# A change to a kernel

A Trainium2 kernel in raw Bass. Each change is traced through the code before it is run; then its result is given, and at the end why.

## The inputs

From the reference program:

~~~python
D_MODEL = 1024
BATCH = 1
SEQ = 128
DEPTH = 2
DEC_BATCH = 1
DEC_SEQ = 256
PAST_LEN = 128
GRID_W = 64
A_HEADS = 4
A_DH = 64
A_DV = 128
B_HEADS = 8
B_DH = 64
NA_ROWS = 8
NA_COLS = 16
C_HEADS = 4
C_DK = 64
C_DV = 128
RET_CHUNK = 128
N_BRANCH = 3
N_EXPERTS = 16
EXPERT_FF = 1024
EC_FACTOR = 2
ROPE_BASE = 10000.0
EPS = 1e-6
Q_BLOCK = 128
NEG_INF = -1e30
A_QK = A_HEADS * 2 * A_DH
A_V = A_HEADS * A_DV
B_W = B_HEADS * B_DH
C_QK = C_HEADS * C_DK
C_V = C_HEADS * C_DV
D_IN = 2 * A_QK + A_V + 3 * B_W + 2 * C_QK + 2 * C_V + N_BRANCH * D_MODEL
kernel_name = 'hybrid_diffusion_trunk_step'
~~~

The reference program's inputs, by name, type and shape:

~~~text
x_prompt: float32 [1, 128, 1024]
x_sample: float32 [1, 256, 1024]
cache_a_k: float32 [1, 2, 128, 4, 2, 64]
cache_a_v: float32 [1, 2, 128, 4, 128]
cache_b_k: float32 [1, 2, 128, 8, 64]
cache_b_v: float32 [1, 2, 128, 8, 64]
state_c_fwd: float32 [1, 2, 4, 64, 128]
state_c_bwd: float32 [1, 2, 4, 64, 128]
c: float32 [1, 1024]
c_ctx: float32 [1024]
w_mod: float32 [2, 1024, 6144]
b_mod: float32 [2, 6144]
norm_mix: float32 [2, 1024]
norm_ffn: float32 [2, 1024]
w_in: float32 [2, 1024, 7680]
diff_lambda: float32 [2, 4, 64]
diff_norm: float32 [2, 512]
na_rpb: float32 [2, 8, 15, 31]
ret_decay: float32 [2, 2, 4]
ret_norm: float32 [2, 512]
w_proj_a: float32 [2, 512, 1024]
w_proj_b: float32 [2, 512, 1024]
w_proj_c: float32 [2, 512, 1024]
w_out: float32 [2, 1024, 1024]
w_router: float32 [2, 1024, 16]
w_exp_gate: float32 [2, 16, 1024, 1024]
w_exp_up: float32 [2, 16, 1024, 1024]
w_exp_down: float32 [2, 16, 1024, 1024]
norm_final: float32 [1024]
~~~

## The kernel

This version passes the check below. Parts that the changes do not touch are left out, as marked.

~~~python
import math
from contextlib import ExitStack
import numpy as np
import concourse.bass as bass
from concourse import mybir
F32 = mybir.dt.float32
ALU = mybir.AluOpType
ACT = mybir.ActivationFunctionType
AX_X = mybir.AxisListType.X
P = 128
D = 1024
KD = D // P
NBLK = 3
T = NBLK * P
CTX = slice(0, P)
LAT = slice(P, T)
DEPTH = 2
GRID_W = 64
HEADS_A = 4
HEADS_B = 8
HEADS_C = 4
RPB_ROWS, RPB_COLS = 15, 31
NE = 16
CAP_CTX = 2 * P // NE
CAP_LAT = 2 * (T - P) // NE
HALF = P // 2
QUAD = 4
QUADS = NE // QUAD
SLOTS = 32
ROWS = CAP_LAT + CAP_CTX
EPS = 1e-6
SCALE = 64 ** -0.5
NEG = -1e30
SLAB = 512
# ... lines 35 to 42 stand in the diff
for _name, _width in (("ident", P), ("ones", P), ("eps", 1), ("one", 1), ("rot", P), ("cos", 2 * P), ("sin", 2 * P),
                      ("below", P), ("above", P), ("is_below", P), ("is_above", P),
                      ("since", P), ("until", P), ("k_until", 1), ("k_since", 1),
                      ("slot", SLOTS), ("window", GRID_W), ("gather_experts", NE)):
# ... lines 47 to 91 left out
    layer = np.zeros((DEPTH, 2), np.float32)
    for l in range(DEPTH):
        lam_init = 0.8 - 0.6 * math.exp(-0.3 * l)
        layer[l] = lam_init, 1.0 - lam_init
    return t, layer
def build(nc, x_in, cvec, cache_kT, cache_v, state_in_dram, w_mod, layer_vectors, layer_scalars,
# ... lines 98 to 102 left out
    with ctx:
# ... lines 104 to 109 left out
        modT_all = sb("modT", [P, DEPTH, 48, 2])
        mod_columns = sb("mod_columns", [P, 12 * 32])
        scale_mix_all = sb("scale_mix", [P, DEPTH, KD, 2])
# ... lines 113 to 115 left out
        square_mem = sb("square", [P, T + SLAB])
        square = square_mem[:, 0:2 * T].rearrange("p (u t) -> p u t", u=2)
        rs = sb("rs", [P, T])
        tmp = sb("tmp", [P, 2, T])
# ... lines 120 to 124 left out
        probsT = wide_cols[:, KD * T + 2048 + 4 * T:KD * T + 2048 + 8 * T].rearrange("p (a b t) -> p a b t", a=2, b=2)
# ... lines 126 to 147 left out
        def c_(name):
            a, b = CONST_AT[name]
            return const[:, a:b]
        ident = c_("ident")
        ones = c_("ones")
# ... lines 153 to 155 left out
        v_rows = dense[:, 24 * T:24 * T + 9 * SLAB].rearrange("p (m b e) -> p m b e", m=3, b=NBLK)
# ... lines 157 to 161 left out
        bias = [bias0, bias1]
# ... lines 163 to 166 left out
        kc_cols = kcT[:].rearrange("p c t -> p (c t)")
# ... lines 168 to 172 left out
        sum_sq = tmp[:, 0, :]
        h_rows = hT[:].rearrange("p k t -> p (k t)").rearrange("p (b d) -> p b d", b=NBLK)
# ... lines 175 to 187 left out
        xgT_by_slot = xgT[:, 0:KD * QUAD * ROWS].rearrange("p (k s) -> p k s", s=ROWS)
        assert 4096 + KD * QUAD * ROWS + 16 == DENSE - 8192
        pick = tmp[:, 0, :].rearrange("p (b e s) -> p b e s", b=NBLK, e=QUAD)
# ... lines 191 to 200 left out
        left = square[:, 0, :]
        chosen = square[:, 1, :]
        place = tmp[:, 0, :]
        psum = ctx.enter_context(nc.psum_tensor("psum", [P, 8, SLAB], F32))
        Z = [0, 1]
        S = [2, 3]
        TR = [4, 7]
        O = [5, 6]
        H_BANKS = Z + S + O
        XG = [Z[0], Z[1], O[0]]
        SC = [Z[0], Z[1], O[0], O[1]]
        def sem(name, per_layer=0):
            s = ctx.enter_context(nc.semaphore(name))
            counts.append((s, per_layer))
            return s
        counts = []
        def from_layer(layer):
            def at(s, n):
                return layer * [k for other, k in counts if other is s][0] + n
            return at
        slab_in = [sem(f"slab_in{i}") for i in range(RING)]
        slab_rest = [sem(f"slab_rest{i}") for i in range(RING)]
        expert_in = [sem(f"expert_in{i}") for i in range(EXPERT_BUFFERS)]
        chain_in = [sem(f"chain_in{i}") for i in range(CHAIN_MODS)]
# ... lines 225 to 227 left out
        const_in_sb = sem("const_in_sb")
# ... lines 229 to 234 left out
        z_full = sem("z_full")
        z_read = sem("z_read")
# ... lines 237 to 255 left out
        nsum = sem("nsum", 2)
        rs_ready = sem("rs_ready", 2)
        mod1_ready = sem("mod1_ready", 1)
        mod2_ready = sem("mod2_ready", 1)
        mod3_ready = sem("mod3_ready", 1)
        norm_mul = sem("norm_mul", 2 * KD)
        h_act = sem("h_act", KD)
        h_dve = sem("h_dve", KD)
        rot_full = sem("rot_full", 8)
        rope_done = sem("rope_done", 8)
        ko_st = sem("ko_st", 32)
        v_stored = sem("v_stored", 32)
        bias_ready = sem("bias_ready", 2)
        s_full = sem("s_full", 24)
# ... lines 270 to 313 left out
        hr_tr = sem("hr_tr", 2 * NBLK)
        hr_ev = sem("hr_ev", 2 * NBLK)
        rows_zero = sem("rows_zero", 3)
# ... lines 317 to 325 stand in the diff
        pgT_read = sem("pgT_read", QUADS)
        gate_h = sem("gate_h", 2 * NE)
        up_h = sem("up_h", 2 * NE)
        silu_ready = sem("silu_ready", NE)
        hid_ready = sem("hid_ready", NE)
        down_full = sem("down_full", 2 * NE)
        down_act = sem("down_act", NE)
        down_dve = sem("down_dve", NE)
        sc_full = sem("sc_full", KD * QUADS)
        sc_read = sem("sc_read", KD * QUADS)
        V, A_, G, M = nc.vector, nc.scalar, nc.gpsimd, nc.tensor
        def chain(eng, s):
# ... lines 338 to 344 left out
        def transpose(out, in_):
            n = in_.shape[0]
            return M.matmul(out, in_, ident[0:n, 0:n], start=True, stop=True, is_transpose=True)
        UNITS = 12
        A_STEPS = UNITS + 2
        Z_FIRST = 11
# ... lines 351 to 354 left out
                    + [(6, j, "T") for j in range(4)] + [(7, j, "rows") for j in range(NBLK)]
                    + [(8, j, "T") for j in range(4)])
# ... lines 357 to 376 stand in the diff
            for n in range(1, len(m)):
                steps += [("modT",) + m[n - 1], ("mod",) + m[n]]
            return steps + [("modT",) + m[-1]]
        CHAIN_FILL = [chain_fill(l) for l in range(DEPTH)]
        FILL = [x for l in range(DEPTH) for x in START_FILL[l] + [("z", l, g) for g in range(Z_FIRST)]
                + [y for step in A_FILL[l] + B_FILL[l] for y in step] + CHAIN_FILL[l]]
# ... lines 383 to 388 stand in the diff
                return kc_cols[:, (j % 2) * SLAB:(j % 2 + 1) * SLAB]
            if j in START_MODS[l]:
                return probsT.rearrange("p a b t -> p (a b t)")[:, (j % 2) * SLAB:(j % 2 + 1) * SLAB]
            return (square, tmp)[j % 2].rearrange("p u t -> p (u t)")[:, 0:SLAB]
        def mod_parts(j):
            return mod_columns[:, 32 * j:32 * j + 32]
        SLABS = [[("mod", j) for j in START_MODS[l]] + [("w_in", j) for j in range(9)] + [("mod", j) for j in DENSE_MODS[l]]
                 + [x for b in range(3) for x in (("w_in", 9 + 2 * b), ("branch", b), ("w_in", 10 + 2 * b))] + [("w_out", 0), ("w_out", 1)]
                 for l in range(DEPTH)]
        def landed(l, n):
            before = sum(len([m for m in range(len(SLABS[k])) if m % RING == n % RING]) for k in range(l))
            return 16 * (before + n // RING + 1)
# ... lines 401 to 451 left out
        with nc.Block() as block:
            @block.sync
            def _(sp):
                def load_slab(layer, n):
                    to, of = slab_into(layer, n), slab_source(layer, n)
                    half = to.shape[1] // 2
# ... lines 458 to 466 left out
                for layer in range(DEPTH):
# ... lines 468 to 472 left out
                    EARLY = 3
                    def buffer_free(i):
# ... lines 475 to 483 left out
                        else:
                            wait_slab_free(sp, layer, SLABS[layer].index(FREED_LAST[(3, 5, 6, 7).index(i)]))
                    first_w_in = len(START_MODS[layer])
                    early_at = [SLABS[layer].index(x) for x in (("w_in", 13), ("branch", 2), ("w_in", 14))]
                    for n in range(first_w_in if layer == 0 else 0, len(SLABS[layer])):
                        if n == (first_w_in + 1 if layer == 0 else RING):
                            if layer == 0:
                                sp.dma_start(const[:, CONST_HEAD:], const_in[:, CONST_HEAD:]).then_inc(const_in_sb, 16)
                                sp.dma_start(final_gain[:], norm_final).then_inc(const_in_sb, 16)
                            else:
                                sp.wait_ge(chunk_ready, layer)
                                sp.wait_ge(sc_full, layer * KD * QUADS)
                            sp.dma_start(layer_rows[:], bass.AP(layer_scalars.tensor, layer_scalars.offset + layer * 266, [[0, P], [1, 266]])).then_inc(small_in, 16)
                            sp.dma_start(kcT[:], cache_kT[layer]).then_inc(keys_in, 16)
                        if n == first_w_in + 3:
# ... lines 499 to 501 left out
                            for b in range(2):
                                sp.dma_start(bias[b], rpb_bias[layer, b]).then_inc(bias_in, 16)
# ... lines 504 to 506 left out
                        if n >= RING:
                            wait_slab_free(sp, layer, n - RING)
                        else:
                            signal, count = expert_used(layer - 1, last_in_buffer(ring_position(layer - 1, n % RING)))
                            sp.wait_ge(signal, count)
                        load_slab(layer, n)
# ... lines 513 to 519 stand in the diff
                        elif i < EXPERT_BUFFERS:
                            buffer_free(i)
                        else:
                            signal, count = expert_used(layer, i - EXPERT_BUFFERS)
# ... lines 524 to 532 left out
            def _(pool):
                link = chain(pool, pool_link)
                pool.wait_ge(const_in_sb, 32)
                for layer in range(DEPTH):
# ... lines 537 to 543 left out
                    for b in bias:
                        rows = b.rearrange("p h (r c) -> p (h r) c", c=GRID_W)
                        G.tensor_tensor(rows, rows, c_("window").unsqueeze(1).to_broadcast([P, 32, GRID_W]), ALU.add).then_inc(bias_ready, 1)
# ... lines 547 to 552 left out
                    G.memset(xgT[:, KD * QUAD * ROWS:KD * QUAD * ROWS + 16], 0.0).then_inc(rows_zero, 1)
            @block.tensor
            def _(pe):
                pe.wait_ge(c_ready, 1)
# ... lines 557 to 573 stand in the diff
                    def mod_slab(l, j):
                        f = f_of("mod", l, j)
                        if (l, j) in CHAIN[layer]:
                            c = CHAIN[layer].index((l, j))
                            pe.wait_ge(chain_in[c], 16 * (layer + 1))
# ... lines 579 to 585 stand in the diff
                            for q in range(4):
                                k = 4 * half + q
                                last = M.matmul(psum[32 * q:32 * q + 32, bank, :], silu_c[:, k, :], w[:, k, :],
                                                start=half == 0, stop=half == 1)
                        last.then_inc(z_full, 1)
                    def mod_transposed(l, j):
# ... lines 592 to 598 stand in the diff
                        n = SLABS[l].index(("w_in", slab))
                        f = f_of("z", l, g)
                        if j == 0:
                            first_half_here(n)
                        bank = bank_free(f)
                        cols = slice(j * P, (j + 1) * P)
                        for k in range(KD):
# ... lines 606 to 611 left out
                            else:
                                last = M.matmul(psum[:, bank, :], hT[:, k, cols], ring[:, n % RING, k, :], start=k == 0, stop=k == KD - 1)
                        last.then_inc(z_full, 1)
                    def a_norm(l, t):
                        f = f_of("norm", l, t)
                        pe.wait_ge(a_sq, at(a_sq, t + 1))
                        M.matmul(psum[:, bank_free(f), 0:T], ones, square[:, t % 2, :], start=True, stop=True).then_inc(z_full, 1)
# ... lines 619 to 624 stand in the diff
                        M.matmul(psum[:, S[c % 2], 0:2 * P], c_("rot"), zT[:, ROTATED[c], LAT], start=True, stop=True).then_inc(rot_full, 1)
                    def fill(step):
                        for kind, l, i in step:
# ... lines 628 to 640 stand in the diff
                            rotated(g - 2)
                    pe.wait_ge(keys_in, at(keys_in, 16))
                    pe.wait_ge(rope_done, at(rope_done, 8))
                    pe.wait_ge(values_in, at(values_in, 16))
                    def scores(n):
                        mixer, u = divmod(n, UNITS)
# ... lines 647 to 659 left out
                    def probs_transposed(n):
                        mixer, u = divmod(n, UNITS)
# ... lines 662 to 671 left out
                    def values(n):
                        mixer, u = divmod(n, UNITS)
# ... lines 674 to 738 left out
                    def c_att(h):
                        c, i = divmod(h, 2)
                        part = slice(64 * i, 64 * i + 64)
# ... lines 742 to 747 left out
                    def c_out(h):
                        c, i = divmod(h, 2)
                        part = slice(64 * i, 64 * i + 64)
# ... lines 751 to 829 left out
                    pe.wait_ge(z_read, f_of(*CHAIN_FILL[layer][2]) + 1)
# ... lines 831 to 841 left out
                    for b in range(NBLK):
                        last = transpose(psum[:, TR[0], b * NE:(b + 1) * NE], place[0:NE, b * P:(b + 1) * P])
                    last.then_inc(slots_tr, 1)
                    pe.wait_ge(hr_ev, at(hr_ev, 2 * NBLK))
                    def gather(quad):
                        pe.wait_ge(pick_ready, at(pick_ready, quad + 1))
                        if quad == 0:
# ... lines 849 to 869 stand in the diff
                                    last = M.matmul(psum[HALF * half:HALF * (half + 1), bank, :], lhsT(k),
                                                    w[:, kk, half * SLAB:(half + 1) * SLAB], start=k == 0, stop=k == KD - 1)
                            last.then_inc(signal, 1)
                    def gathered_chunk(expert):
                        def chunk(k):
                            at = (k * QUAD + expert % QUAD) * ROWS
# ... lines 876 to 884 stand in the diff
                    def up_product(expert):
                        if expert >= 1:
                            pe.wait_ge(hid_ready, at(hid_ready, expert))
                        product(expert, 2, S[1], up_h, gathered_chunk(expert))
                    def hidden_transposed(expert):
                        pe.wait_ge(hid_ready, at(hid_ready, expert + 1))
                        if expert >= 1:
                            pe.wait_ge(ht_read, at(ht_read, expert))
# ... lines 893 to 895 left out
                    def down_product(expert):
                        pe.wait_ge(ht_read, at(ht_read, expert + 1))
                        if expert >= 1:
                            pe.wait_ge(down_act, at(down_act, expert))
                            pe.wait_ge(down_dve, at(down_dve, expert))
                        product(expert, 4, TR[1], down_full, lambda k: hidT[:, k % 4, k // 4, :])
                    def picks_transposed(quad):
                        pe.wait_ge(pick_g_ready, at(pick_g_ready, quad + 1))
                        if quad >= 1:
                            pe.wait_ge(sc_read, at(sc_read, KD * quad))
# ... lines 906 to 908 left out
                    def scatter(quad):
                        pe.wait_ge(down_act, at(down_act, QUAD * (quad + 1)))
                        pe.wait_ge(down_dve, at(down_dve, QUAD * (quad + 1)))
# ... lines 912 to 918 stand in the diff
                            if n >= 4:
                                pe.wait_ge(sc_read, at(sc_read, KD * quad + n - 3))
                            cols = slice((n % 4) * P, (n % 4 + 1) * P)
                            M.matmul(psum[:, SC[n % 4], CTX], out_ctx[n // 4][:, cols], pick_gT[:, CTX], start=True, stop=True)
                            M.matmul(psum[:, SC[n % 4], LAT], out_lat[n // 4][:, cols], pick_gT[:, LAT], start=True, stop=True).then_inc(sc_full, 1)
# ... lines 924 to 929 left out
                    for e in range(NE):
# ... lines 931 to 942 left out
                        if e + 1 < NE:
                            up_product(e + 1)
# ... lines 945 to 953 stand in the diff
                def squares(layer, mixer):
                    at = from_layer(layer)
                    first = mixer * KD
                    for k in range(KD):
                        if mixer:
                            sc.wait_ge(w_read, at(w_read, k + 1))
                        elif layer:
                            sc.wait_ge(sc_read, at(sc_read, 0) - KD + k + 1)
                        if first + k >= 2:
                            sc.wait_ge(sq_used, at(sq_used, first + k - 1))
                        A_.activation(square[:, k % 2, :], xT[:, k, :], ACT.Square).then_inc(sq_ready, 1)
# ... lines 965 to 970 left out
                for layer in range(DEPTH):
                    at = from_layer(layer)
                    modT, scale_mix, scale_ffn = modT_all[:, layer], scale_mix_all[:, layer], scale_ffn_all[:, layer]
                    def inverse_rms(bank, n):
                        sc.wait_ge(nsum, at(nsum, n))
                        link(A_.activation(rs[:], psum[:, bank, 0:T], ACT.Ln, scale=1.0 / D, bias=c_("eps")))
                        A_.activation(rs[:], rs[:], ACT.Exp, scale=-0.5).then_inc(rs_ready, 1)
                    def modulate(mixer, scale, shift):
                        for k in range(KD):
                            if k not in DVE_MODULATES[mixer]:
                                sc.wait_ge(norm_mul, at(norm_mul, mixer * KD + k + 1))
                                for g, cols in enumerate((CTX, LAT)):
                                    last = A_.activation(hT[:, k, cols], hT[:, k, cols], ACT.Identity,
                                                         bias=modT[:, shift + k, g:g + 1], scale=scale[:, k, g:g + 1])
                                last.then_inc(h_act, 1)
                    def read_mod(l, j):
                        f = f_of("mod", l, j)
# ... lines 988 to 999 stand in the diff
                        f = f_of("z", l, g)
# ... lines 1001 to 1007 stand in the diff
                            A_.activation(zT[:, chunk, :], psum[:, Z[f % 2], 0:T], ACT.Copy, scale=s).then_inc(z_read, 1)
                    def read_norm(l, t):
                        f = f_of("norm", l, t)
# ... lines 1011 to 1013 left out
                        A_.activation(tmp[:, t % 2, :], psum[:, Z[f % 2], 0:T], ACT.Ln, scale=1.0 / P, bias=c_("eps")).then_inc(z_read, 1)
                        sc.wait_ge(z_read, f + 1)
                        A_.activation(tmp[:, t % 2, :], tmp[:, t % 2, :], ACT.Exp, scale=-0.5).then_inc(nrs, 1)
                    def read(step):
                        for kind, l, i in step:
# ... lines 1019 to 1029 stand in the diff
                    A_.activation(lamb[:, 2:4], lamb[:, 0:2], ACT.Exp).then_inc(lam_exp, 1)
                    sc.wait_ge(abs_ready, at(abs_ready, 1))
                    link(A_.activation(decay_t[:, 1], decay_t[:, 0], ACT.Exp, scale=-1.0))
                    A_.activation(decay_t[:, 2], decay_t[:, 1], ACT.Ln, bias=c_("one")).then_inc(ln_ready, 1)
# ... lines 1034 to 1038 left out
                    for d, (row, col) in enumerate((("since", "k_until"), ("until", "k_since"))):
                        for c in range(2):
                            for i in range(2):
                                part = slice(64 * i, 64 * i + 64)
# ... lines 1043 to 1045 left out
                    for i in range(2):
                        part = slice(64 * i, 64 * i + 64)
# ... lines 1048 to 1052 left out
                    sc.wait_ge(z_read, f_of("z", layer, 10) + 1)
                    sc.dma_start(new_av[layer], v_rows[:, 0, 0, :]).then_inc(v_stored, 16)
                    sc.dma_start(new_ak[layer], zT[:, AK:AK + 4, CTX]).then_inc(ko_st, 16)
                    def exps(n):
                        mixer, u = divmod(n, UNITS)
# ... lines 1058 to 1063 left out
                        for i in range(2):
                            dst = probs[:, n % 2, i, 0:keys]
                            last = A_.activation(dst, psum[:, S[i], 0:keys] if own else dst, ACT.Exp,
                                                 bias=small[:, n % 2, i:i + 1], scale=SCALE if own else 1.0,
# ... lines 1068 to 1075 left out
                    def read_o(n):
                        mixer, u = divmod(n, UNITS)
# ... lines 1078 to 1114 left out
                    for m in range(3 * KD):
# ... lines 1116 to 1119 left out
                        if 3 <= m <= HEADS_C + 2:
# ... lines 1121 to 1124 left out
                            A_.activation(c_rs[:, h % 2, :], psum[:, TR[1], 0:T], ACT.Ln, scale=1.0 / P, bias=c_("eps")).then_inc(crs, 1)
                            sc.wait_ge(crs, at(crs, h + 1))
                            A_.activation(c_rs[:, h % 2, :], c_rs[:, h % 2, :], ACT.Exp, scale=-0.5).then_inc(crs_read, 1)
                        if 1 <= m <= HEADS_C:
# ... lines 1129 to 1132 left out
                            A_.activation(c_raw[:, h % 2, :], psum[:, O[h % 2], 0:T], ACT.Copy).then_inc(co_read, 1)
# ... lines 1134 to 1136 left out
                        A_.activation(gate_e[m % 2], psum[:, Z[1], 0:T], ACT.Exp, scale=-1.0).then_inc(gate_exp, 1)
# ... lines 1138 to 1145 left out
                    for n in range(2 * NBLK):
                        A_.activation(h_rows[:, n // 2, (n % 2) * 512:(n % 2 + 1) * 512], psum[:, H_BANKS[n], :], ACT.Copy).then_inc(hr_ev, 1)
                    read(CHAIN_FILL[layer][3:6])
                    sc.wait_ge(stored, at(stored, 32))
# ... lines 1150 to 1156 stand in the diff
                        sc.wait_ge(gate_h, at(gate_h, 2 * expert + 2))
                        if expert >= 1:
                            sc.wait_ge(hid_ready, at(hid_ready, expert))
                        A_.activation(act, psum[:, S[0], :], ACT.Silu).then_inc(silu_ready, 1)
                    late = CHAIN_FILL[layer][6:]
                    read_gathered(0)
                    silu(0)
                    read(late[0:3])
                    for e in range(NE):
# ... lines 1166 to 1173 stand in the diff
                        A_.activation(hidT.rearrange("p q h s -> p (q h s)"), psum[:, TR[0], :], ACT.Copy).then_inc(ht_read, 1)
                        if e == 0:
                            read(late[5:])
                        if nth == 2 and quad + 1 < QUADS:
                            read_gathered(quad + 1)
                        sc.wait_ge(down_full, at(down_full, 2 * e + 2))
# ... lines 1180 to 1188 stand in the diff
                then = chain(dve, dve_link)
                steps = [0, 0]
                def add_square(layer, mixer, k):
                    at = from_layer(layer)
                    first = mixer * KD
                    dve.wait_ge(sq_ready, at(sq_ready, first + k + 1))
                    if k:
                        dve.wait_ge(sq_used, at(sq_used, first + k))
                        V.tensor_tensor(sum_sq, sum_sq, square[:, k % 2, :], ALU.add).then_inc(sq_used, 1)
                    else:
                        V.tensor_copy(sum_sq, square[:, 0, :]).then_inc(sq_used, 1)
                def finish_mods(l, first, last):
                    dve.wait_ge(vec_in, 16)
                    dve.wait_ge(z_read, f_of("modT", l, last) + 1)
                    cols = slice(4 * first, 4 * (last + 1))
                    n = 4 * (last + 1 - first)
                    of = mod_columns[:, 32 * first:32 * (last + 1)].rearrange("p (c q g) -> p c g q", q=4, g=2)
                    then(V.reduce_sum(modT_all[:, l, cols, :], of, axis=AX_X))
                    then(V.tensor_tensor(modT_all[:, l, cols, :], modT_all[:, l, cols, :],
                                         vecT_all[:, l, cols].unsqueeze(2).to_broadcast([P, n, 2]), ALU.add))
                def finish_scale(l, out, rows, gain):
                    return V.scalar_tensor_tensor(out=out[:, l], in0=modT_all[:, l, rows, :], scalar=1.0,
                                                  in1=vecT_all[:, l, gain].unsqueeze(2).to_broadcast([P, KD, 2]), op0=ALU.add, op1=ALU.mult)
# ... lines 1212 to 1215 left out
                for layer in range(DEPTH):
                    at = from_layer(layer)
                    modT, scale_mix, scale_ffn, vecT = modT_all[:, layer], scale_mix_all[:, layer], scale_ffn_all[:, layer], vecT_all[:, layer]
                    def normed(mixer, is_modulated, scale, shift):
                        dve.wait_ge(rs_ready, at(rs_ready, 1 + mixer))
                        for k in range(KD):
                            V.tensor_tensor(hT[:, k, :], xT[:, k, :], rs[:], ALU.mult).then_inc(norm_mul, 1)
                        is_modulated()
                        for k in DVE_MODULATES[mixer]:
                            dve.wait_ge(norm_mul, at(norm_mul, mixer * KD + k + 1))
                            for g, cols in enumerate((CTX, LAT)):
                                last = V.tensor_scalar(hT[:, k, cols], hT[:, k, cols], scale[:, k, g:g + 1], modT[:, shift + k, g:g + 1],
# ... lines 1228 to 1236 stand in the diff
                        dve.wait_ge(const_in_sb, 32)
                    dve.wait_ge(small_in, at(small_in, 16))
                    dve.wait_ge(norm_mul, at(norm_mul, KD))
                    pairs = lam_rows.rearrange("p (a i) d -> p a i d", i=2)
                    prod = rs[:, 0:P].rearrange("p (a d) -> p a d", a=2)
# ... lines 1242 to 1253 left out
                    for c in range(8):
# ... lines 1255 to 1259 left out
                        V.tensor_tensor(zT[:, ROTATED[c], LAT], zT[:, ROTATED[c], LAT], tmp[:, c % 2, 0:2 * P], ALU.add).then_inc(rope_done, 1)
                    def row_max(n):
                        mixer, u = divmod(n, UNITS)
# ... lines 1263 to 1280 left out
                    def normalise(n):
                        mixer, u = divmod(n, UNITS)
# ... lines 1283 to 1398 left out
                    def then_of(part, ins):
                        steps[part] += 1
                        ins.then_inc(top_link[part], 1)
                    def wait_for(part):
                        if steps[part]:
                            dve.wait_ge(top_link[part], steps[part])
                    for r in range(CAP_LAT // 8):
                        for part, (cols, cap) in enumerate(parts):
                            if r < cap // 8:
                                wait_for(part)
                                then_of(part, V.max(best[rows, 8 * part:8 * part + 8], left[rows, cols]))
                        for part, (cols, cap) in enumerate(parts):
                            if r < cap // 8:
                                wait_for(part)
                                then_of(part, V.match_replace(left[rows, cols], best[rows, 8 * part:8 * part + 8], left[rows, cols], -1.0))
                    for part, (cols, cap) in enumerate(parts):
                        wait_for(part)
                        then_of(part, V.tensor_scalar(chosen[rows, cols], left[rows, cols], 0.0, None, ALU.is_lt))
                    for part, (cols, cap) in enumerate(parts):
                        wait_for(part)
                        then_of(part, V.tensor_tensor_scan(place[rows, cols], chosen[rows, cols], chosen[rows, cols], 0.0, ALU.add, ALU.max))
                    for part, (cols, cap) in enumerate(parts):
                        wait_for(part)
                        V.tensor_tensor(place[rows, cols], place[rows, cols], chosen[rows, cols], ALU.mult).then_inc(slots_ready, 1)
                    dve.wait_ge(slots_tr, at(slots_tr, 1))
                    V.tensor_copy(slot_of, psum[:, TR[0], 0:NBLK * NE].rearrange("p (b e) -> p b e", b=NBLK)).then_inc(slots_ev, 1)
                    dve.wait_ge(slots_ev, at(slots_ev, 1))
                    dve.wait_ge(rows_zero, at(rows_zero, 3))
                    def choose(quad):
# ... lines 1428 to 1442 stand in the diff
                        if expert >= 1:
                            dve.wait_ge(ht_full, at(ht_full, expert))
                        V.tensor_tensor(hid, act, psum[:, S[1], :], ALU.mult).then_inc(hid_ready, 1)
                    def residual(quad):
                        for n in range(KD):
# ... lines 1448 to 1451 left out
                            last.then_inc(sc_read, 1)
# ... lines 1453 to 1457 left out
                    for e in range(NE):
                        quad, nth = divmod(e, QUAD)
# ... lines 1460 to 1469 stand in the diff
                            if quad + 1 < QUADS:
                                choose(quad + 1)
                        if e + 1 < NE:
                            gated(e + 1)
                        if nth == 2 and quad + 1 < QUADS:
# ... lines 1475 to 1490 left out
def kernel(**inputs):
# ... lines 1492 to 1507 left out
    bias = _np.zeros((DEPTH, 2, P, HEADS_B, 4, GRID_W), _np.float32)
# ... lines 1509 to 1553 left out
~~~

## The check

Each version is built for the chip and then run in the instruction-level simulator with its race detector on. The run must end, and the outputs must be finite and agree with the reference within bounds. A version can fail by a data race, a semaphore race, a deadlock, NaN or inf, wrong values, a read of memory that it has not written, or a refusal by the build. The simulator fills memory that was never written with NaN and refuses most reads of bytes that still belong to an earlier tile. The race detector takes semaphore waits and drains, with what follows from them, as order. Queue order serves between TensorE's matmuls and transposes, except in the row-tile case below; on another engine it does not order a compute instruction's write after an earlier compute instruction's read, whatever the distance. It also counts as data races, when nothing orders them, two engines on one PSUM bank and 32-partition quadrant, reads included; two matmuls from different row tiles of one tiling mode into one bank and quadrant; and two Pool instructions in which different Q7 cores both read or both write the same 16 partitions, the cores being counted from each operand's start partition. A wait on an engine's compute instruction covers its earlier compute instructions. Most reads of SBUF or PSUM bytes last written under another tensor's name are refused, padding included.

## Change 1, to the kernel above

~~~diff
--- before.py
+++ after.py
@@ -35,8 +35,8 @@
 RING = 4
 EXPERT_SLABS = 6
 EXPERT_BUFFERS = 9
-CHAIN_MODS = 6
-DVE_MODULATES = ((0, 2, 3, 5, 6), (2, 4, 7))
+CHAIN_MODS = 3
+DVE_MODULATES = ((6, 7), (6, 7))
 DENSE = 3 * KD * SLAB + 1552
 CONST_AT = {}
 _at = 0
@@ -317,9 +317,9 @@
         cg_exp = sem("cg_exp", 1)
         pick_ready = sem("pick_ready", QUADS)
         pick_g_ready = sem("pick_g_ready", QUADS)
-        xg_full = sem("xg_full", 3 * QUADS)
+        xg_full = sem("xg_full", 4 * QUADS)
         xg_act = sem("xg_act", 2 * QUADS)
-        xg_dve = sem("xg_dve", QUADS)
+        xg_dve = sem("xg_dve", 2 * QUADS)
         ht_full = sem("ht_full", NE)
         ht_read = sem("ht_read", NE)
         pgT_full = sem("pgT_full", QUADS)
@@ -357,20 +357,22 @@
         EXPERT_ORDER = ([(0, s) for s in range(4)]
                         + [x for e in range(NE) for x in [(e + 1, s) for s in range(4) if e + 1 < NE] + [(e, 4), (e, 5)]])
         assert len(EXPERT_ORDER) == NE * EXPERT_SLABS
-        START_MODS = [[0, 1, 2, 3], [4, 5]]
-        DENSE_MODS = [[4, 5, 6, 7, 8, 9], [6, 7, 8, 9]]
-        CHAIN = [[(0, 10), (0, 11), (1, 0), (1, 1), (1, 2), (1, 3)], [(1, 10), (1, 11)]]
+        START_MODS = [[0, 1, 2, 3], [2, 3]]
+        DENSE_MODS = [[4, 5, 6, 7, 8, 9, 11], [4, 5, 6, 7, 8, 9]]
+        CHAIN = [[(0, 10), (1, 0), (1, 1)], [(1, 10), (1, 11)]]
         START_FILL = [[("mod", 0, 0), ("mod", 0, 1), ("modT", 0, 0), ("mod", 0, 2), ("modT", 0, 1), ("mod", 0, 3), ("modT", 0, 2), ("modT", 0, 3)],
-                      [("mod", 1, 4), ("mod", 1, 5), ("modT", 1, 4), ("modT", 1, 5)]]
+                      [("mod", 1, 2), ("modT", 1, 2), ("mod", 1, 3), ("modT", 1, 3)]]
         A_FILL = [[[("z", l, Z_FIRST + t)] for t in range(14)] for l in range(DEPTH)]
         def dense_mods(l):
             m = DENSE_MODS[l]
             steps = [[("mod", l, m[0]), ("mod", l, m[1])]]
             for n in range(1, len(m)):
                 steps.append([("modT", l, m[n - 1])] + ([("mod", l, m[n + 1])] if n + 1 < len(m) else [("modT", l, m[n])]))
-            return steps + [[]] * (6 - len(steps))
-        B_FILL = [[[("norm", l, t), ("z", l, 25 + t)] for t in range(4)] + [[("z", l, 25 + t)] for t in range(4, 8)] + dense_mods(l)
+            return [[]] * (A_STEPS - 7 - len(steps)) + steps
+        B_FILL = [[[("norm", l, t), ("z", l, 25 + t)] for t in range(4)] + [[("z", l, 25 + t)] for t in range(4, 7)]
+                  + [([("z", l, 32)] if t == 0 else []) + step for t, step in enumerate(dense_mods(l))]
                   for l in range(DEPTH)]
+        assert all(len(steps) == A_STEPS for steps in B_FILL)
         def chain_fill(l):
             m = CHAIN[l]
             steps = [("mod",) + m[0]]
@@ -383,6 +385,8 @@
         def f_of(kind, l, i):
             return FILL.index((kind, l, i))
         DENSE_FILLERS = [f_of("mod", l, 10) for l in range(DEPTH)]
+        def filler_bank(f):
+            return (S if FILL[f] in START_FILL[1] else Z)[f % 2]
         ALL_FILLERS = [f_of(*CHAIN_FILL[l][-1]) + 1 for l in range(DEPTH)]
         def mod_rows(l, j):
             if (l, j) in CHAIN[0] + CHAIN[1]:
@@ -513,7 +517,7 @@
                     for c, (l, j) in enumerate(CHAIN[layer]):
                         buffer_free(CHAIN_AT[c])
                         sp.dma_start(whole_slab(BUFFERS[layer][CHAIN_AT[c]]), w_mod[l, j]).then_inc(chain_in[c], 16)
-                    for i in range(EARLY, NE * EXPERT_SLABS):
+                    for i in [6, 3, 7, 8, 4, 5] + list(range(EXPERT_BUFFERS, NE * EXPERT_SLABS)):
                         if i in CHAIN_AT[0:len(CHAIN[layer])]:
                             l, j = CHAIN[layer][CHAIN_AT.index(i)]
                             sp.wait_ge(z_full, f_of("mod", l, j) + 1)
@@ -557,17 +561,17 @@
                 pe.wait_ge(head_in, 16)
                 for layer in range(DEPTH):
                     at = from_layer(layer)
-                    def first_half_here(n):
-                        pe.wait_ge(slab_in[n % RING], landed(layer, n))
-                    def second_half_here(n):
-                        pe.wait_ge(slab_rest[n % RING], landed(layer, n))
-                    def slab_here(n):
-                        first_half_here(n)
-                        second_half_here(n)
+                    def first_half_here(n, l=layer):
+                        pe.wait_ge(slab_in[n % RING], landed(l, n))
+                    def second_half_here(n, l=layer):
+                        pe.wait_ge(slab_rest[n % RING], landed(l, n))
+                    def slab_here(n, l=layer):
+                        first_half_here(n, l)
+                        second_half_here(n, l)
                     def bank_free(f):
                         if f >= 2:
                             pe.wait_ge(z_read, f - 1)
-                        return Z[f % 2]
+                        return filler_bank(f)
                     def norm_sum(bank, n):
                         pe.wait_ge(sq_used, at(sq_used, n))
                         M.matmul(psum[:, bank, 0:T], ones, sum_sq, start=True, stop=True).then_inc(nsum, 1)
@@ -579,7 +583,7 @@
                             w = whole_slab(BUFFERS[layer][CHAIN_AT[c]])
                         else:
                             n = SLABS[l].index(("mod", j))
-                            slab_here(n)
+                            slab_here(n, l)
                             w = ring[:, n % RING]
                         bank = bank_free(f)
                         for half in range(2):
@@ -592,7 +596,7 @@
                         f = f_of("modT", l, j)
                         pe.wait_ge(z_read, max(f_of("mod", l, j) + 1, f - 1))
                         for c in range(4):
-                            last = transpose(psum[:, Z[f % 2], c * P:(c + 1) * P], mod_rows(l, j)[:, c * P:(c + 1) * P])
+                            last = transpose(psum[:, filler_bank(f), c * P:(c + 1) * P], mod_rows(l, j)[:, c * P:(c + 1) * P])
                         last.then_inc(z_full, 1)
                     def z_group(l, g):
                         slab, j, kind = Z_GROUPS[g]
@@ -619,6 +623,7 @@
                     def rotated(c):
                         pe.wait_ge(z_read, f_of("z", layer, c) + 1)
                         if c == 0:
+                            pe.wait_ge(const_in_sb, 32)
                             pe.wait_ge(rs_ready, at(rs_ready, 1))
                         if c >= 2:
                             pe.wait_ge(rope_done, at(rope_done, c - 1))
@@ -628,13 +633,12 @@
                             {"mod": mod_slab, "modT": mod_transposed, "z": z_group, "norm": a_norm}[kind](l, i)
                     if layer == 0:
                         fill(START_FILL[0][:3])
-                        norm_sum(S[0], KD)
+                        norm_sum(TR[0], KD)
                         fill(START_FILL[0][3:])
-                        pe.wait_ge(const_in_sb, 32)
                     else:
-                        pe.wait_ge(sc_read, at(sc_read, 0) - 2)
-                        fill(START_FILL[layer])
-                        norm_sum(S[0], KD)
+                        fill(START_FILL[layer][1:3])
+                        norm_sum(TR[0], KD)
+                        fill(START_FILL[layer][3:])
                     for g in range(Z_FIRST):
                         z_group(layer, g)
                         if g >= 2 and g - 2 < 8:
@@ -849,21 +853,25 @@
                             pe.wait_ge(z_read, f_of(*CHAIN_FILL[layer][0:6][-1]) + 1)
                         if quad >= 2:
                             pe.wait_ge(sc_read, at(sc_read, KD * (quad - 1)))
-                        for k in range(KD):
-                            for b in (1, 2):
-                                last = M.matmul(psum[:, XG[k // 4], (k % 4) * P:(k % 4 + 1) * P], h_rows[:, b, k * P:(k + 1) * P],
-                                                pick[:, b].rearrange("p e s -> p (e s)"), start=b == 1, stop=b == 2)
-                            if k % 4 == 3:
-                                last.then_inc(xg_full, 1)
-                        for k in range(KD):
-                            last = M.matmul(psum[:, XG[2], k * HALF:(k + 1) * HALF], h_rows[:, 0, k * P:(k + 1) * P],
-                                            pick[:, 0, :, 0:CAP_CTX], start=True, stop=True)
-                        last.then_inc(xg_full, 1)
+                        for half in range(2):
+                            chunks = range(4 * half, 4 * half + 4)
+                            for k in chunks:
+                                for b in (1, 2):
+                                    last = M.matmul(psum[:, XG[half], (k % 4) * P:(k % 4 + 1) * P], h_rows[:, b, k * P:(k + 1) * P],
+                                                    pick[:, b].rearrange("p e s -> p (e s)"), start=b == 1, stop=b == 2)
+                            last.then_inc(xg_full, 1)
+                            for k in chunks:
+                                last = M.matmul(psum[:, XG[2], k * HALF:(k + 1) * HALF], h_rows[:, 0, k * P:(k + 1) * P],
+                                                pick[:, 0, :, 0:CAP_CTX], start=True, stop=True)
+                            last.then_inc(xg_full, 1)
                     def product(expert, s0, bank, signal, lhsT):
                         for s in (s0, s0 + 1):
                             i = EXPERT_ORDER.index((expert, s))
                             w = BUFFERS[layer][i % EXPERT_BUFFERS]
                             pe.wait_ge(expert_in[i % EXPERT_BUFFERS], expert_landed(layer, i))
+                            if expert % QUAD == 0 and s < 2:
+                                pe.wait_ge(xg_act, at(xg_act, 2 * (expert // QUAD) + s + 1))
+                                pe.wait_ge(xg_dve, at(xg_dve, 2 * (expert // QUAD) + s + 1))
                             for kk in range(KD // 2):
                                 k = (s % 2) * (KD // 2) + kk
                                 for half in range(2):
@@ -876,9 +884,6 @@
                             return xgT[:, at:at + HALF]
                         return chunk
                     def gate_product(expert):
-                        if expert % QUAD == 0:
-                            pe.wait_ge(xg_act, at(xg_act, 2 * (expert // QUAD + 1)))
-                            pe.wait_ge(xg_dve, at(xg_dve, expert // QUAD + 1))
                         if expert >= 1:
                             pe.wait_ge(silu_ready, at(silu_ready, expert))
                         product(expert, 0, S[0], gate_h, gathered_chunk(expert))
@@ -912,7 +917,7 @@
                         pe.wait_ge(pgT_read, at(pgT_read, quad + 1))
                         if quad + 1 < QUADS:
                             pe.wait_ge(xg_act, at(xg_act, 2 * (quad + 2)))
-                            pe.wait_ge(xg_dve, at(xg_dve, quad + 2))
+                            pe.wait_ge(xg_dve, at(xg_dve, 2 * (quad + 2)))
                         if quad == 0:
                             pe.wait_ge(z_read, ALL_FILLERS[layer])
                         for n in range(KD):
@@ -945,9 +950,13 @@
                         if nth == 2 and quad + 1 < QUADS:
                             gather(quad + 1)
                         down_product(e)
+                    if layer + 1 < DEPTH:
+                        pe.wait_ge(silu_ready, at(silu_ready, NE))
+                        pe.wait_ge(hid_ready, at(hid_ready, NE))
+                        fill(START_FILL[layer + 1][0:1])
                     scatter(QUADS - 1)
                 pe.wait_ge(sq_used, 2 * KD * DEPTH + KD)
-                M.matmul(psum[:, S[0], 0:T], ones, sum_sq, start=True, stop=True).then_inc(nsum, 1)
+                M.matmul(psum[:, TR[0], 0:T], ones, sum_sq, start=True, stop=True).then_inc(nsum, 1)
             @block.scalar
             def _(sc):
                 link = chain(sc, act_link)
@@ -988,12 +997,12 @@
                         sc.wait_ge(z_full, f + 1)
                         if j == DENSE_MODS[l][0] and (l, j) not in CHAIN[layer]:
                             sc.wait_ge(a_done, at(a_done, 4))
-                        A_.activation(mod_rows(l, j), psum[:, Z[f % 2], :], ACT.Copy).then_inc(z_read, 1)
+                        A_.activation(mod_rows(l, j), psum[:, filler_bank(f), :], ACT.Copy).then_inc(z_read, 1)
                     def read_modT(l, j):
                         f = f_of("modT", l, j)
                         sc.wait_ge(z_full, f + 1)
                         A_.activation(mod_parts(j).rearrange("p (c q g) -> p c q g", c=4, q=4),
-                                      psum[:, Z[f % 2], :].rearrange("p (c q w) -> p c q w", c=4, q=4)[:, :, :, 0:2],
+                                      psum[:, filler_bank(f), :].rearrange("p (c q w) -> p c q w", c=4, q=4)[:, :, :, 0:2],
                                       ACT.Copy).then_inc(z_read, 1)
                     def read_z(l, g):
                         slab, j, kind = Z_GROUPS[g]
@@ -1001,7 +1010,7 @@
                         sc.wait_ge(z_full, f + 1)
                         if kind == "rows":
                             mixer = {2: 0, 5: 1, 7: 2}[slab]
-                            A_.activation(v_rows[:, mixer, j, :], psum[:, Z[f % 2], :], ACT.Copy).then_inc(z_read, 1)
+                            A_.activation(v_rows[:, mixer, j, :], psum[:, filler_bank(f), :], ACT.Copy).then_inc(z_read, 1)
                         else:
                             chunk = {0: AQ, 1: AK, 3: BQ, 4: BK, 6: CQ, 8: CG}[slab] + j
                             s = SCALE if chunk in (CK, CK + 1) else 1.0
@@ -1019,11 +1028,12 @@
                             {"mod": read_mod, "modT": read_modT, "z": read_z, "norm": read_norm}[kind](l, i)
                     if layer == 0:
                         read(START_FILL[0][:3])
-                        inverse_rms(S[0], 1)
+                        inverse_rms(TR[0], 1)
                         read(START_FILL[0][3:])
                     else:
-                        read(START_FILL[layer])
-                        inverse_rms(S[0], 1)
+                        read(START_FILL[layer][1:3])
+                        inverse_rms(TR[0], 1)
+                        read(START_FILL[layer][3:])
                     sc.wait_ge(mod1_ready, at(mod1_ready, 1))
                     modulate(0, scale_mix, 0)
                     sc.wait_ge(lam_sum, at(lam_sum, 1))
@@ -1150,7 +1160,7 @@
                     A_.preload_act_table(ACT.Silu)
                     def read_gathered(quad):
                         for part in range(2):
-                            sc.wait_ge(xg_full, at(xg_full, 3 * quad + part + 1))
+                            sc.wait_ge(xg_full, at(xg_full, 4 * quad + 2 * part + 1))
                             A_.activation(xgT_by_slot[:, 16 * part:16 * (part + 1), 0:CAP_LAT],
                                           psum[:, XG[part], :].rearrange("p (k s) -> p k s", s=CAP_LAT), ACT.Copy).then_inc(xg_act, 1)
                     def silu(expert):
@@ -1166,8 +1176,6 @@
                         quad, nth = divmod(e, QUAD)
                         if e + 1 < NE:
                             silu(e + 1)
-                        else:
-                            A_.preload_act_table_set("natural_log_exp_and_others")
                         if e == 0:
                             read(late[3:5])
                         sc.wait_ge(ht_full, at(ht_full, e + 1))
@@ -1180,9 +1188,13 @@
                         for half in range(2):
                             last = A_.activation(out_lat[half][SLOTS * nth:SLOTS * (nth + 1)], psum[HALF * half:HALF * half + CAP_LAT, TR[1], :], ACT.Copy)
                         last.then_inc(down_act, 1)
+                        if e == NE - 1:
+                            A_.preload_act_table_set("natural_log_exp_and_others")
+                    if layer + 1 < DEPTH:
+                        read(START_FILL[layer + 1][0:1])
                     squares(layer + 1, 0)
                 sc.wait_ge(nsum, 2 * DEPTH + 1)
-                link(A_.activation(rs[:], psum[:, S[0], 0:T], ACT.Ln, scale=1.0 / D, bias=c_("eps")))
+                link(A_.activation(rs[:], psum[:, TR[0], 0:T], ACT.Ln, scale=1.0 / D, bias=c_("eps")))
                 A_.activation(rs[:], rs[:], ACT.Exp, scale=-0.5).then_inc(rs_ready, 1)
             @block.vector
             def _(dve):
@@ -1228,9 +1240,8 @@
                                                        ALU.mult, ALU.add)
                             last.then_inc(h_dve, 1)
                     def first_modulation():
-                        if layer == 0:
-                            finish_mods(0, 0, 3)
-                            finish_scale(0, scale_mix_all, slice(8, 16), slice(48, 56)).then_inc(mod1_ready, 1)
+                        finish_mods(layer, 0, 3)
+                        finish_scale(layer, scale_mix_all, slice(8, 16), slice(48, 56)).then_inc(mod1_ready, 1)
                         dve.wait_ge(mod1_ready, at(mod1_ready, 1))
                     normed(0, first_modulation, scale_mix, 0)
                     if layer == 0:
@@ -1428,15 +1439,17 @@
                         experts = slice(QUAD * quad, QUAD * (quad + 1))
                         shape = [P, NBLK, QUAD, SLOTS]
                         if quad:
-                            dve.wait_ge(xg_full, at(xg_full, 3 * quad))
+                            dve.wait_ge(xg_full, at(xg_full, 4 * quad))
                             dve.wait_ge(pgT_full, at(pgT_full, quad))
                         V.tensor_tensor(pick, c_("slot").unsqueeze(1).unsqueeze(1).to_broadcast(shape),
                                         slot_of[:, :, experts].unsqueeze(3).to_broadcast(shape), ALU.is_equal).then_inc(pick_ready, 1)
                         dve.wait_ge(pick_ready, at(pick_ready, quad + 1))
                         V.tensor_tensor(pick_g, pick, aff[:, :, experts].unsqueeze(3).to_broadcast(shape), ALU.mult).then_inc(pick_g_ready, 1)
                     def read_gathered(quad):
-                        dve.wait_ge(xg_full, at(xg_full, 3 * quad + 3))
-                        V.tensor_copy(xgT_by_slot[:, :, CAP_LAT:ROWS], psum[:, XG[2], :].rearrange("p (k s) -> p k s", s=CAP_CTX)).then_inc(xg_dve, 1)
+                        for part in range(2):
+                            dve.wait_ge(xg_full, at(xg_full, 4 * quad + 2 * part + 2))
+                            V.tensor_copy(xgT_by_slot[:, 16 * part:16 * (part + 1), CAP_LAT:ROWS],
+                                          psum[:, XG[2], 256 * part:256 * (part + 1)].rearrange("p (k s) -> p k s", s=CAP_CTX)).then_inc(xg_dve, 1)
                     def gated(expert):
                         dve.wait_ge(silu_ready, at(silu_ready, expert + 1))
                         dve.wait_ge(up_h, at(up_h, 2 * expert + 2))
@@ -1460,10 +1473,8 @@
                         if nth == 0 and quad:
                             residual(quad - 1)
                         if e == 1:
+                            dve.wait_ge(z_read, ALL_FILLERS[layer])
                             finish_mods(layer, 10, 11)
-                            if layer + 1 < DEPTH:
-                                finish_mods(layer + 1, 0, 3)
-                                finish_scale(layer + 1, scale_mix_all, slice(8, 16), slice(48, 56)).then_inc(mod1_ready, 1)
                         if nth == 1:
                             dve.wait_ge(pgT_full, at(pgT_full, quad + 1))
                             V.tensor_copy(pick_gT, psum[:, SC[3], 0:T]).then_inc(pgT_read, 1)
~~~

### Trace

1. The hunks, in order.
 - a: `CHAIN_MODS` 6→3; `DVE_MODULATES` becomes (6,7) twice.
 - b: `xg_full` rises to 4 per quad and `xg_dve` to 2.
 - c: the mod schedule: `START_MODS`, `DENSE_MODS`, `CHAIN`, the fill lists and the `A_STEPS` padding.
 - d: `filler_bank` puts `START_FILL[1]` on S, banks 2 and 3.
 - e: the expert load order becomes 6,3,7,8,4,5, then 9 and up.
 - f: the slab helpers take a layer; `mod_slab` and `mod_transposed` use `filler_bank`.
 - g: the `const_in_sb` wait moves into `rotated(0)`.
 - h: the start norm sums move to `TR[0]`, bank 4; the `sc_read` wait is removed.
 - i: `gather` is split in halves over XG, banks 0, 1 and 5; the `product` waits are per half.
 - j: `START_FILL[1][0:1]` is issued before the last scatter.
 - k: ACT reads use the new banks; the table preload moves.
 - l: DVE finishes mods 0..3 in each layer's first modulation, and reads gathered context columns in two parts.

2. Hunk a. For mixer 0, ACT takes k=0..5 and DVE takes 6 and 7. `modulate` iterates over `if k not in DVE_MODULATES[mixer]`, so every k is covered once. `h_act` and `h_dve` have KD counts per layer. ACT increments 6+6=12 over two norms, whereas KD=8 is declared. Is that a miscount? In the passing code ACT took 3 chunks and then 5, total 8, and DVE took 5 and then 3, total 8. The new totals per layer are ACT 12 and DVE 4. The declarations `h_act = sem("h_act", KD)` and `h_dve = sem("h_dve", KD)` are unchanged, and `from_layer` multiplies that per-layer number. If mixer 1 really is the second row, layer 1 waits would be `8 + n` for h_dve, while only 4 increments came from layer 0. The waits themselves and the use of `normed` and `modulate` for the second norm are in omitted lines, including the rest of DVE's loops. It must therefore be asked where h_dve is awaited.

3. Following step 2: layer 0 increments `h_dve` by 4 in all. A layer 1 wait of the form `at(h_dve, 2)` would ask for 8+2=10, while the total over everything is at most 4+2=6 at that point. Such a wait would never be met. The printed z-group region, lines 606 to 611, leaves out how `h_act` and `h_dve` are waited. The second-norm waits are unseen too. The count disagreement is visible, but its form as a hang depends on unseen waits. In layer 0 the first modulation gives `h_act` 6 and `h_dve` 2, which a computed wait could follow. Any such fault would show in layer 1, or at layer 0's second norm.

4. Hunk c. `CHAIN_FILL[0]` is mod(0,10), modT(0,10), mod(1,0), modT(1,0), mod(1,1), modT(1,1): six steps. Index `[2]` is mod(1,0), `[3:6]` holds the rest, and `late` is empty. `CHAIN_FILL[1]` has four steps, so `[3:6]` is one step. Dense steps for l=0: 7 mods give 1+6=7 steps, padding `14-7-7`=0; B_FILL is 4+3+7=14. For l=1: 6 mods give 6 steps plus one empty, again 14. z 32 rides on t=0 in both. `A_STEPS` is 14, so the assertion holds.

5. Who supplies the mods of layer 1? Mods 0 and 1 come from chain 0, 2 and 3 from start, 4..9 from dense, and 10 and 11 from chain 1. Layer 0: 0..3 start, 4..9 and 11 dense, 10 chain. All twelve appear in each layer. `finish_mods(layer, 0, 3)` waits `f_of("modT", l, 3) + 1`; modT(1,3) is last in START_FILL[1], and FILL puts the chain before it, so that count covers mods 0 and 1.

6. Hunks d, f and j. `START_FILL[1][0]` on S needs silu(15) and hid(15) to have left banks 2 and 3. The lines `pe.wait_ge(silu_ready, at(silu_ready, NE))` and the matching `hid_ready` wait close that. `slab_here(n, l)` with l=1 uses `landed(1, 0)`, whose load waits on an expert signal of layer 0; `down_product(15)` precedes the fill on PE. The destination `probsT` lies in `wide_cols`; its other tenants at that time are in omitted lines.

7. Hunk h. The removed wait `at(sc_read, 0) - 2` guarded Z banks 0 and 1, last filled by scatter n=4,5. Does anything still protect them at z group 0? `norm_sum(TR[0], KD)` waits `sq_used`, which follows `sq_ready`; those squares wait `at(sc_read, 0) - KD + k + 1`, at k=7 every scatter read. That closes it. Bank 4 was last read by the hidT copy, and ACT's squares come after that copy's signal has been waited on by `down_product`. No conflict appears.

8. Hunk g. Nothing printed on PE before `rotated(0)` uses `rot`; `ident` and `ones` lie at the front of the constants, whose head is awaited by `head_in`. DVE keeps its own `const_in_sb` wait.

9. Hunk i, `product`. For experts 0, 4, 8 and 12, slab s=0 uses k=0..3, whose slots are `k*QUAD+e`, 0..15, part 0; s=1 uses 16..31, part 1. The waits `2*(expert//QUAD)+s+1` name exactly those parts. The consumers are matched.

10. Hunk i, producer, quad 0, layer 0, banks 0, 1 and 5.
 - half 0: PE writes bank 0, `last.then_inc(xg_full, 1)` → 1; then k=0..3 write bank 5 columns `k * HALF`, 0..255; → 2.
 - half 1: PE writes bank 1 → 3; then k=4..7 write bank 5 columns 256..511 → 4.
 DVE, part 0: `dve.wait_ge(xg_full, at(xg_full, 4 * quad + 2 * part + 2))` passes at 2, then it copies `psum[:, XG[2], 256 * part:256 * (part + 1)]`, bank 5 columns 0..255, all 128 partitions.

11. Does PE wait for that read before its k=4..7 matmuls into bank 5? Inside the `for half` loop there is no wait at all; the waits all stand above it. `xg_dve` is awaited by PE only in `product` and `scatter`, both later. So the DVE read of bank 5 and the PE writes to bank 5 are unordered. Disjoint columns do not help: the Trainium skill's PSUM page says a collision is per bank and 32-partition quadrant, whichever bytes are touched, and tells authors to guard by bank. Both accesses span all four quadrants.

12. Was this protected before? The old DVE read waited for 3*quad+3, after all eight context chunks, so PE had finished with bank 5. The ACT reads remain safe: bank 0 at 4q+1 and bank 1 at 4q+3 are not rewritten inside the gather. The defect is confined to bank 5. It repeats for quad 1 (count 6 against writes before 8) through quad 3 (14 against 16).

13. Remaining places. `choose` waits `4 * quad`, the full gather of the previous quad. `scatter` waits `2 * (quad + 2)` on both counts, the next quad's two parts. The preload move changes no data. The load order in hunk e depends on `CHAIN_AT` and `FREED_LAST`, left out.

14. Weighing. The bank 5 conflict rests on printed lines, has no ordering edge on any schedule, and arises at layer 0's first gather. The `h_act`/`h_dve` count question of step 3 would bite, if at all, through unseen waits, possibly already at layer 0's second norm, and cannot be settled. The forecast is a data race: PE writing the second half of `XG[2]` against DVE copying the first half.

Verdict before the run: it fails with a data race (chance of passing: 3 in 100).

### Result

The version failed with a data race.

~~~text
RaceCondition: Single-core race (core 0)
WRITE(tmp) without proper synchronization with prior op READ(tmp) which is PE instruction #650, but this WRITE is only synchronized with PE instructions through #643.
Prior Instruction I-1613 :  PE Matmult wait:S[z_read]>=56 out=[dt.float32@psum_set+512:[[4096, 128], [1, 128]]] in=[dt.float32@const_set:[[1780, 128], [1, 128]], dt.float32@tmp_set:[[768, 128], [1, 128]]] start_tensor_calc=True stop_tensor_calc=True is_transpose=True tile_size=(128, 128) tile_position=(0, 0) 
Current Instruction I-6676 : ACT Activation wait:S[z_full]>=57 out=[dt.float32@tmp_set:[[768, 128], [1, 512]]] in=[dt.float32@psum_set:[[4096, 128], [1, 512]], 0, 1, 0] func=ActivationFunctionType.Copy  update:S[z_read]++1
~~~

## Trying a fix

The reader is a transpose waiting on `z_read` 56 with output in bank 1. Counting `FILL` for layer 0 gives 45 fillers before `("mod", 0, 4)`, so f=56 is mod 11 and f=57 is modT 9. The writer waits on `z_full` 57: it is `read_mod(0, 11)`, at f=56. `mod_rows` picks `(square, tmp)[j % 2]`, and 9 and 11 both give `tmp`, so mod 11 overwrites mod 9 with no wait for its transpose. Appending 11 after 9 in `DENSE_MODS[0]` set this off. Rows must alternate by list position; that keeps the schedule and leaves layer 1 unchanged. The chain is single-buffered and the start list alternates. Steps 11 and 3 hold two further faults behind this one: bank 5 is read by DVE while PE still writes it, and the modulation totals, 12 and 4, no longer equal the declared KD.

~~~diff
--- before.py
+++ after.py
@@ -37,5 +37,5 @@
 EXPERT_BUFFERS = 9
 CHAIN_MODS = 3
-DVE_MODULATES = ((6, 7), (6, 7))
+DVE_MODULATES = ((6, 7), (2, 3, 4, 5, 6, 7))
 DENSE = 3 * KD * SLAB + 1552
 CONST_AT = {}
@@ -394,5 +394,5 @@
             if j in START_MODS[l]:
                 return probsT.rearrange("p a b t -> p (a b t)")[:, (j % 2) * SLAB:(j % 2 + 1) * SLAB]
-            return (square, tmp)[j % 2].rearrange("p u t -> p (u t)")[:, 0:SLAB]
+            return (square, tmp)[DENSE_MODS[l].index(j) % 2].rearrange("p u t -> p (u t)")[:, 0:SLAB]
         def mod_parts(j):
             return mod_columns[:, 32 * j:32 * j + 32]
@@ -1448,5 +1448,5 @@
                     def read_gathered(quad):
                         for part in range(2):
-                            dve.wait_ge(xg_full, at(xg_full, 4 * quad + 2 * part + 2))
+                            dve.wait_ge(xg_full, at(xg_full, 4 * quad + 4))
                             V.tensor_copy(xgT_by_slot[:, 16 * part:16 * (part + 1), CAP_LAT:ROWS],
                                           psum[:, XG[2], 256 * part:256 * (part + 1)].rearrange("p (k s) -> p k s", s=CAP_CTX)).then_inc(xg_dve, 1)
~~~

Mod 11 now goes to `square`, whose last reader, modT 8 at f=55, is covered by the wait for `z_full` 57. DVE reads bank 5 only after all four gather signals, and PE does not wait for DVE inside the gather's `for half` loop, so no cycle arises. Modulation totals return to eight on each engine per layer. The risks are left-out users of `square` after the dense mods, left-out `h_act` waits, and the tenants of `probsT` at the early layer 1 start. Chance of passing: 42 in 100.

The patched version passed the check.

The run confirms the three patched lines together, none of them alone; the patched version was not run on a chip. The `mod_rows` line cures the reported race. The `xg_full` line gives up the first context copy's overlap with the second half of the gather. The third line drops mixer 1's row (6, 7). "Steps 11 and 3 hold two further faults" goes too far: step 3's fault is a guess at left-out waits. "The chain is single-buffered" is wrong: `mod_rows` gives a chain mod one of two halves of `kc_cols` by `j % 2`. Two neighbours may share a half, as 10 and 0 do, because `chain_fill` puts each `modT` before the next `mod`.

## Why change 1 failed

The deciding rule is the message's: a write must be synchronised with a prior read. Before the change, `DENSE_MODS` ran over consecutive numbers and 11 stood in the chain, so `j % 2` alternated and each copy waited on the transposes that had emptied its buffer. A chip is open to harm: the Trainium skill's architecture page calls unsynchronised access to one memory a real hazard, and if ACT writes first, mod 9 is lost (not run).

The trace in hindsight. The forecast was right, but by a wrong cause: steps 10 to 12 decided it on bank 5, while the reported race is on `tmp`, earlier in layer 0. Step 4 counted the dense steps correctly but did not ask which buffer `mod_rows` gives 9 and 11. The bank 5 finding stands in the code as a second fault that no run reported; the patched version removes it by holding both DVE copies for all four gather signals. The doubt in steps 2 and 3 (12 ACT and 4 DVE increments against 8 declared) rests on left-out waits. The patched version brings both totals back to 8, so its run does not settle whether the other totals would hang. Step 13 left the load order open; the patched version passed with that order unchanged.

To carry over. When a list that feeds a two-buffer rotation chosen by item number changes, write out the buffer of each neighbour and check that the old contents' last read is waited on before the new write.
